# A change to a kernel

A Trainium2 kernel in raw Bass. Each change is traced through the code before it is run; then its result is given, and at the end why.

## The inputs

From the reference program:

~~~python
D_MODEL = 1024
BATCH = 1
SEQ = 1024
DEPTH = 2
DEC_BATCH = 8
DEC_SEQ = 4
PAST_LEN = 8192
PAGE_SIZE = 128
HEAD_DIM = 64
A_HEADS = 8
A_KV_HEADS = 2
CMP_LEN = 32
CMP_STRIDE = 16
CMP_HID = 128
SEL_BLOCK = 64
N_SEL = 16
SWA_WIN = 512
B_HEADS = 4
DILATIONS = ((128, 1), (512, 4), (2048, 16))
C_HEADS = 16
C_KV_HEADS = 4
NUM_BUCKETS = 32
MAX_DISTANCE = 2048
Q_BLOCK = 128
RMS_EPS = 1e-6
NEG = -1e30
TINY = 1e-30
FORCE = 1e9
N_EVEN = (DEPTH + 1) // 2
N_ODD = DEPTH // 2
A_WIDTH = A_HEADS * HEAD_DIM
B_WIDTH = B_HEADS * HEAD_DIM
C_WIDTH = C_HEADS * HEAD_DIM
KV_A = A_KV_HEADS * HEAD_DIM
KV_C = C_KV_HEADS * HEAD_DIM
BIAS_HEADS = A_HEADS + len(DILATIONS) * B_HEADS
EVEN_SIZES = (A_WIDTH, 2 * KV_A, 2 * KV_A, 2 * KV_A, 3 * A_HEADS, A_WIDTH) + (3 * B_WIDTH,) * len(DILATIONS) + (B_WIDTH,)
ODD_SIZES = (C_WIDTH, KV_C, KV_C, C_HEADS, C_WIDTH)
EVEN_IN = sum(EVEN_SIZES)
ODD_IN = sum(ODD_SIZES)
F32 = jnp.float32
kernel_name = 'nsa_dilated_fox_hybrid_step'
def setup_inputs(seed: int = 0) -> dict:
    key = jax.random.key(seed)
    keys = iter(jax.random.split(key, 32))
    n_pages = PAST_LEN // PAGE_SIZE
    n_pool = (5 * DEC_BATCH * n_pages + 3) // 4
    def nrm(shape, scale=1.0):
        return scale * jax.random.normal(next(keys), shape, F32)
    page_table = jax.random.permutation(next(keys), n_pool)[:DEC_BATCH * n_pages].reshape(DEC_BATCH, n_pages).astype(jnp.int32)
    return {
        'x_prompt': nrm((BATCH, SEQ, D_MODEL)),
        'x_sample': nrm((DEC_BATCH, DEC_SEQ, D_MODEL)),
        'cache_nsa': nrm((N_EVEN, n_pool, PAGE_SIZE, 4, A_KV_HEADS, HEAD_DIM)),
        'cache_nsa_win': nrm((N_EVEN, DEC_BATCH, min(SWA_WIN, PAST_LEN), 2, A_KV_HEADS, HEAD_DIM)),
        'cache_dil_w128': nrm((N_EVEN, DEC_BATCH, min(DILATIONS[0][0], PAST_LEN), 2, B_HEADS, HEAD_DIM)),
        'cache_dil_w512': nrm((N_EVEN, DEC_BATCH, min(DILATIONS[1][0], PAST_LEN), 2, B_HEADS, HEAD_DIM)),
        'cache_dil_w2048': nrm((N_EVEN, DEC_BATCH, min(DILATIONS[2][0], PAST_LEN), 2, B_HEADS, HEAD_DIM)),
        'cache_fox': nrm((N_ODD, n_pool, PAGE_SIZE, 2, C_KV_HEADS, HEAD_DIM)),
        'cache_fox_logf': jax.nn.log_sigmoid(2.0 + nrm((N_ODD, n_pool, PAGE_SIZE, C_HEADS))),
        'page_table': page_table,
        'rel_bias': nrm((NUM_BUCKETS, BIAS_HEADS), 0.5),
        'norm_e': 1.0 + nrm((N_EVEN, D_MODEL), 0.05),
        'w_in_e': nrm((N_EVEN, D_MODEL, EVEN_IN), D_MODEL ** -0.5),
        'cmp_pe': nrm((N_EVEN, 2, CMP_LEN, HEAD_DIM), 0.1),
        'cmp_w1': nrm((N_EVEN, 2, CMP_LEN * HEAD_DIM, CMP_HID), (CMP_LEN * HEAD_DIM) ** -0.5),
        'cmp_w2': nrm((N_EVEN, 2, CMP_HID, HEAD_DIM), CMP_HID ** -0.5),
        'w_out_e': nrm((N_EVEN, A_WIDTH + B_WIDTH, D_MODEL), (A_WIDTH + B_WIDTH) ** -0.5),
        'norm_o': 1.0 + nrm((N_ODD, D_MODEL), 0.05),
        'w_in_o': nrm((N_ODD, D_MODEL, ODD_IN), D_MODEL ** -0.5),
        'b_f': 2.0 + nrm((N_ODD, C_HEADS), 0.1),
        'w_out_o': nrm((N_ODD, C_WIDTH, D_MODEL), C_WIDTH ** -0.5),
        'norm_f': 1.0 + nrm((D_MODEL,), 0.05),
    }
def setup_inputs(seed=0):
    import zlib
    import numpy as np
    out = dict(_drawn_inputs(seed))
    spreads = {}
    factors = {'cache_nsa': 3.221, 'cmp_pe': 4.245}
    for name, (base, spread) in spreads.items():
        noise = np.random.default_rng([zlib.crc32(name.encode()), seed]).standard_normal(out[name].shape)
        drawn = base * np.exp(spread * noise) if base else spread * noise
        out[name] = jnp.asarray(drawn.astype(out[name].dtype))
    for name, factor in factors.items():
        out[name] = (out[name] * factor).astype(out[name].dtype)
    return out
~~~

## The kernel

This version passes the check below. Parts that the changes do not touch are left out, as marked.

~~~python
import math
from contextlib import ExitStack, contextmanager
import numpy as np
import concourse.bass as bass
from concourse import mybir
F32 = mybir.dt.float32
ALU = mybir.AluOpType
ACT = mybir.ActivationFunctionType
AX = mybir.AxisListType
ds = bass.ds
D_MODEL = 1024
SEQ = 1024
DEC_BATCH = 8
# ... lines 14 to 21 left out
CMP_LEN, CMP_STRIDE, CMP_HID = 32, 16, 128
# ... lines 23 to 27 left out
N_TOK = DEC_BATCH * DEC_SEQ
N_ALL = SEQ + N_TOK
TILES = SEQ // 128
BIAS_HEADS = A_HEADS + 3 * B_HEADS
N_PAGES = PAST // PAGE
N_POOL = (5 * DEC_BATCH * N_PAGES + 3) // 4
SCALE = HD ** -0.5
QA, KCMP, VCMP, KSEL, VSEL, KWIN, VWIN, GA, ZA, B0 = 0, 512, 640, 768, 896, 1024, 1152, 1280, 1304, 1816
# ... lines 36 to 40 left out
CMP_OUT = [(8 * N_PAGES - 1), (SEQ // CMP_STRIDE - 1)]
# ... lines 42 to 110 left out
    def sem(n):
        held.append(nc.alloc_semaphore(f"{name}_{n}"))
        return held[-1]
# ... lines 114 to 117 left out
    for src, dst in ((E.cache_nsa_win, E.o_win_sample), (E.cache_dil_w128, E.o_dil0_sample), (E.cache_dil_w512, E.o_dil1_sample),
                     (E.cache_dil_w2048, E.o_dil2_sample)):
# ... lines 120 to 122 left out
def project(nc, E, name, sources, gain, weights, out, width, chunks, tail, with_chunk=None):
    KT = D_MODEL // 128
    with ExitStack() as s:
        sb = lambda n, sh: s.enter_context(nc.sbuf_tensor(f"{name}_{n}", sh, F32))
        sem = s.enter_context(signals(nc, name))
        PS = E.PS
        xT = sb("xT", [128, KT, N_ALL])
# ... lines 130 to 136 left out
        x_in, x_free, sumsq, mean, root, normed, turned, xt_done = map(sem, (
            "x_in", "x_free", "sumsq", "mean", "root", "normed", "turned", "xt_done"))
        w_free, prod, evac, g_in, junk = map(sem, ("w_free", "prod", "evac", "g_in", "junk"))
        w_in = [sem("w_in0"), sem("w_in1")]
        stored = [sem(f"stored{t}") for t in range(TILES + 1)]
# ... lines 142 to 149 left out
                def body(i, n):
                    sp.wait_ge(x_free, i + 1)
                    sp.dma_start(x[0:n, :], sources(i, n)).then_inc(x_in, 16)
# ... lines 153 to 155 left out
                def body(i, n):
                    act.wait_ge(x_in, 16 * i + 16)
                    nc.scalar.activation(sq[0:n, :], x[0:n, :], ACT.Square, accum_out=st[0:n, 0:1]).then_inc(sumsq, 1)
                    act.wait_ge(mean, i + 1)
                    nc.scalar.activation(st[0:n, 2:3], st[0:n, 1:2], ACT.Sqrt).then_inc(root, 1)
# ... lines 161 to 179 left out
                def body(i, n):
                    pe.wait_ge(normed, i + 1)
                    pe.sem_inc(junk, 1)
                    for k in range(KT):
                        last = nc.tensor.transpose(PS[:, k * n:(k + 1) * n], xn[0:n, k * 128:(k + 1) * 128], E.ident[0:n, 0:n])
                    last.then_inc(turned, 1)
# ... lines 186 to 199 left out
                def body(c, c2, half, n):
                    sp.wait_ge(w_free, c + 1)
                    sp.dma_start(w[:, half, :, 0:n],
                                 weights[:, ds(c * width, n)].rearrange("(k p) n -> p k n", p=128)).then_inc(w_in[half], 16)
                    if with_chunk and n == width:
                        with_chunk(sp, E, c)
# ... lines 206 to 227 left out
                def body(c, c2, half, n):
                    for t in range(TILES + 1):
                        dve.wait_ge(prod, c * (TILES + 1) + t + 1)
                        dve.sem_inc(junk, 1)
                        dve.wait_ge(stored[t], c * 16 + 16)
                        bank = (half * (TILES + 1) + t) % 6
                        nc.vector.tensor_copy(o[0:size(t), t, 0:n], PS[0:size(t), bank * 512:bank * 512 + n]).then_inc(evac, 1)
# ... lines 235 to 239 left out
                def body(c, c2, half, n):
                    for t in range(TILES + 1):
                        act.wait_ge(evac, c * (TILES + 1) + t + 7)
                        act.dma_start(out[t * 128:t * 128 + size(t), ds(c * width, n)], o[0:size(t), t, 0:n]).then_inc(stored[t], 16)
# ... lines 244 to 246 left out
def make_bias_rows(nc, E):
    kinds = [(0, 0, 8), (1, 0, 8), (2, 8, 4), (3, 12, 4), (4, 16, 4)]
    n = 1152
    with ExitStack() as s:
        sb = lambda nm, sh: s.enter_context(nc.sbuf_tensor(f"rows_{nm}", sh, F32))
# ... lines 252 to 254 left out
        cmp_b = sb("cmp", [128, 8, 120])
        sem = s.enter_context(signals(nc, "rows"))
        loaded, prod, copied, stored = map(sem, ("loaded", "prod", "copied", "stored"))
        cuts = [(0, 512), (512, 1024), (1024, n)]
        with nc.Block() as block:
            @block.sync
            def _(sp):
# ... lines 262 to 264 left out
                at = 0
# ... lines 266 to 292 left out
def prompt_pairs(nc, E, name, pairs):
    NPAIR = len(pairs)
    with ExitStack() as s:
        sb = lambda n, sh: s.enter_context(nc.sbuf_tensor(f"{name}_{n}", sh, F32))
        sem = s.enter_context(signals(nc, name))
        PS = E.PS
# ... lines 299 to 305 left out
        S = sb("S", [128, 4, 2, 1024])
# ... lines 307 to 312 left out
        (score, s_free, limit, prob, turned, value, oT_ok, fin_mm, fin_ok, stored, junk, prep_mm, prep_ok, masked, rd_ok) = map(sem, (
            "score", "s_free", "limit", "prob", "turned", "value", "oT_ok", "fin_mm", "fin_ok", "stored", "junk", "prep_mm", "prep_ok",
            "masked", "rd_ok"))
        copied = [sem("copied0"), sem("copied1")]
# ... lines 317 to 323 left out
        units, unit_at = [], []
# ... lines 325 to 365 left out
        def groups(i):
            per = -(-count[i] // 4)
# ... lines 368 to 370 left out
        def prep_slots(p, n):
# ... lines 372 to 375 left out
            at = 2 * n if n < twice else n + twice
            return [x for x in [at] if x < total_], [at + 1] if n < twice else []
        with nc.Block() as block:
            @block.sync
            def _(sp):
                def load(p):
# ... lines 382 to 452 left out
            def _(pe):
                def hold(signal, value_):
                    if value_ > 0:
                        pe.wait_ge(signal, value_)
                        pe.sem_inc(junk, 1)
# ... lines 458 to 461 left out
                def prepare(p, j):
# ... lines 463 to 477 left out
                    else:
                        h, c, w = x
                        hold(b_in[u], 16 * 2 * (p // 2 + 1))
                        at = c - (1024 - width[p])
# ... lines 482 to 496 left out
                def turn(i):
                    p, n = steps[i]
                    kw = KW[p]
                    at = -1
                    for g, h, j0, nb in groups(i):
                        if h != at:
                            hold(prob, 2 * i + h + 1)
                            at = h
# ... lines 505 to 526 left out
                def finish(p, half):
                    bank6()
                    done["fin"] += 1
                    hold(oT_ok, 2 * p + half + 1)
                    for i in range(4):
                        last = nc.tensor.transpose(PS[:, PREP + 128 * i:PREP + 128 * i + 128], oT[:, half, 128 * i:128 * i + 128], E.ident[:])
                    last.then_inc(fin_mm, 1)
# ... lines 534 to 555 left out
            def _(dve):
                V = nc.vector
                def hold(signal, value_):
                    if value_ > 0:
                        dve.wait_ge(signal, value_)
                        dve.sem_inc(junk, 1)
# ... lines 562 to 607 left out
                def copies(i):
                    p, n = steps[i]
                    for g, h, j0, nb in groups(i):
                        if g % 2:
                            dve.wait_ge(turned, g + 1)
                            V.tensor_copy(pT[0:KW[p], i % 2, h, 128 * j0:128 * (j0 + nb)], t_at(g, KW[p], 0, 128 * nb)).then_inc(copied[1], 1)
                def finish(p, half):
                    u = p % 2
                    x = o[:, u, 4 * half:4 * half + 4]
                    hold(fin_mm, 2 * p + half + 1)
                    V.tensor_scalar(rd[:], x[:, :, :, HD + 1], TINY, None, ALU.max)
                    dve.drain()
                    V.reciprocal(rd[:], rd[:])
                    dve.drain()
                    V.tensor_tensor(x[:, :, :, 0:HD], PS[:, PREP:PREP + 512].rearrange("p (n h d) -> p n h d", n=4, h=2),
                                    rd[:].unsqueeze(3).to_broadcast([128, 4, 2, HD]), ALU.mult).then_inc(fin_ok, 1)
# ... lines 624 to 635 left out
            def _(act):
                def prepare(p, j):
# ... lines 638 to 643 left out
                    if kind == "q":
                        nc.scalar.activation(qT[:, u, 512 * x:512 * x + 512], PS[:, PREP:PREP + 512], ACT.Copy, scale=SCALE).then_inc(prep_ok, 1)
# ... lines 646 to 651 left out
                def probs(i):
                    p, n = steps[i]
                    act.wait_ge(limit, i + 1)
                    for h in range(2):
                        x = S[:, i % 4, h, 0:length[i]]
                        nc.scalar.activation(x, x, ACT.Exp, bias=st[:, i % 4, h:h + 1], accum_out=o[:, p % 2, n, h, HD + 1:HD + 2]).then_inc(prob, 1)
                def copies(i):
                    p, n = steps[i]
                    for g, h, j0, nb in groups(i):
                        if g % 2 == 0:
                            act.wait_ge(turned, g + 1)
                            nc.scalar.activation(pT[0:KW[p], i % 2, h, 128 * j0:128 * (j0 + nb)], t_at(g, KW[p], 0, 128 * nb), ACT.Copy).then_inc(copied[0], 1)
# ... lines 664 to 673 left out
                for i, (p, n) in enumerate(steps):
                    early, late = prep_slots(p + 1, n)
                    copies(i)
# ... lines 677 to 680 left out
                    if n == 4:
                        half_out(p, 0)
                    if p and n == 0:
                        half_out(p - 1, 1)
# ... lines 685 to 861 stand in the diff
    CT = P * C
    W = P * 128
    GT = sum(halves)
    new = new_kv is not None
# ... lines 866 to 868 left out
    with ExitStack() as s:
        sb = lambda n, sh: s.enter_context(nc.sbuf_tensor(f"{name}_{n}", sh, F32))
        sem = s.enter_context(signals(nc, name))
        PS = E.PS
        q_rows = sb("q_rows", [N_TOK, H * HD])
        q_pairs = sb("q_pairs", [N_TOK, P, R, 2 * HD])
        q = sb("q", [128, P, DEC_BATCH, C])
# ... lines 876 to 879 left out
        S = sb("S", [128, NT, CT])
# ... lines 881 to 900 left out
        (q_in, q_paired, q_turned, q_copied, zeroed, oh_in, oh_free, bias_mm, bias_ok, b_in, b_free, new_in, new_free, v_new_in, v_new_free,
         mx_ok, mx_T, diag_ok, m_all, shifted, expd, sums, den, o_ok, oT_ok, oT_in, o_done, stored, step_ok, sel_in, sel_mm, sel_free,
         pn_ok, ranked, sel_out, junk) = map(sem, (
# ... lines 904 to 906 left out
        k_in, k_free, v_in, v_free, k_turned, k_copied, scored, s_free = (
            [sem(f"{n}{j}") for j in range(NH)] for n in
            ("k_in", "k_free", "v_in", "v_free", "k_turned", "k_copied", "scored", "s_free"))
        uses = [NG + (new and j == 0) for j in range(NH)]
        def groups(eng, body, peel=False):
# ... lines 912 to 992 left out
        with nc.Block() as block:
# ... lines 994 to 1006 left out
                    def body(g, last):
                        for j in range(NH):
                            sp.wait_ge(k_free[j], b * NG + g + 1)
                            sp.sem_inc(junk, 1)
                            load_k(sp, b, g, j, kb[j], k_in[j])
# ... lines 1012 to 1019 left out
                    def body(g, last):
                        for j in range(NH):
                            pool.wait_ge(v_free[j], b * NG + g + 1)
                            pool.sem_inc(junk, 1)
                            load_v(pool, b, g, j, vb[j], v_in[j])
                    groups(pool, body)
            @block.tensor
            def _(pe):
                def hold(signal, value):
                    pe.wait_ge(signal, value)
                    pe.sem_inc(junk, 1)
# ... lines 1031 to 1037 left out
                with pe.Fori(0, DEC_BATCH) as b:
                    def turn(j, buf, n):
                        for i in range(n):
                            for p in range(P):
                                last = nc.tensor.transpose(PS[:, kt_bank(j) + (p * n + i) * 128:kt_bank(j) + (p * n + i) * 128 + 128],
                                                           buf[:, i, p * 128:p * 128 + 128], E.ident[:])
                        last.then_inc(k_turned[j], 1)
# ... lines 1045 to 1058 left out
                    def body(g, last):
                        for j in range(NH):
                            hold(k_in[j], 16 * loads[j] * (b * NG + g + 1))
                            turn(j, kb[j], halves[j])
                            pe.drain().then_inc(k_free[j], 1)
                        for j in range(NH):
                            score(j, halves[j], b * uses[j] + (new and j == 0) + g)
# ... lines 1066 to 1101 left out
                    def body(g, last):
                        for j in range(NH):
                            hold(v_in[j], 16 * loads[j] * (b * NG + g + 1))
                            value(vb[j], halves[j], new + g * GT + sum(halves[:j]), not new and j == 0, last and j == NH - 1)
                            pe.drain().then_inc(v_free[j], 1)
# ... lines 1107 to 1112 left out
                def hold(signal, value):
                    dve.wait_ge(signal, value)
                    dve.sem_inc(junk, 1)
# ... lines 1116 to 1138 left out
                    def body(g, last):
                        for j in range(NH):
                            use = b * uses[j] + (new and j == 0) + g
                            tile = g * GT + sum(halves[:j])
                            take_fox(j, halves[j], tile, use) if fox else take(j, halves[j], new + tile, use)
# ... lines 1144 to 1220 left out
                    def body(g, last):
                        for j in range(NH):
                            copy(j, halves[j], b * uses[j] + (new and j == 0) + g)
# ... lines 1224 to 1234 left out
def paged_attention(nc, E, name, src, q0, P, R, new_kv, pool, column, bias, out, select=None):
# ... lines 1236 to 1238 left out
    W = P * 128
    H = 2 * P * R
    UP = 4
    GP = 8
# ... lines 1243 to 1249 left out
    with ExitStack() as s:
        sb = lambda n, sh: s.enter_context(nc.sbuf_tensor(f"{name}_{n}", sh, F32))
        sem = s.enter_context(signals(nc, name))
        PS = E.PS
# ... lines 1254 to 1258 left out
        S = sb("S", [128, NT, CT])
# ... lines 1260 to 1347 left out
        kv = sb("kv", [128, N_PAGES, 2 * W])
        with nc.Block() as block:
            @block.sync
            def _(sp):
                with sp.Fori(0, DEC_BATCH) as b:
# ... lines 1353 to 1362 left out
                    for g in range(GROUPS):
                        sp.wait_ge(kv_free[g], b + 1)
                        sp.sem_inc(junk, 1)
                        _, pages = nc.values_load_multi_w_load_instructions(E.page_table[ds(b, 1), g * GP:(g + 1) * GP], engines=(sp.engine,),
                                                                            min_val=0, max_val=N_POOL - 1)
# ... lines 1368 to 1379 left out
            def _(pe):
                def hold(signal, value):
                    pe.wait_ge(signal, value)
                    pe.sem_inc(junk, 1)
# ... lines 1384 to 1388 left out
                with pe.Fori(0, DEC_BATCH) as b:
                    def turn(u):
                        n = UP if u else 1
                        if u % 2 == 1:
                            hold(kv_in[(u - 1) // 2], 16 * GP * (b + 1))
                        for i in range(n):
                            x = kv[:, (u - 1) * UP + i, :] if u else new[:]
                            for p in range(P):
                                a = (u % 2) * 1024 + (p * n + i) * 128
                                last = nc.tensor.transpose(PS[:, a:a + 128], x[:, p * 128:p * 128 + 128], E.ident[:])
                        last.then_inc(k_turned, 1)
# ... lines 1400 to 1456 left out
            def _(dve):
                V = nc.vector
                def hold(signal, value):
                    dve.wait_ge(signal, value)
                    dve.sem_inc(junk, 1)
# ... lines 1462 to 1465 left out
                with dve.Fori(0, DEC_BATCH) as b:
# ... lines 1467 to 1516 left out
                    V.tensor_scalar(diag[0:CT, :], E.ident[0:CT, 0:CT], m[:, 1:2], None, ALU.mult).then_inc(diag_ok, 1)
# ... lines 1518 to 1550 left out
                    dve.wait_ge(stored, 16 * (b + 1))
                    dve.sem_inc(junk, 1)
            @block.scalar
            def _(act):
                with act.Fori(0, DEC_BATCH) as b:
# ... lines 1556 to 1558 left out
                        nc.scalar.activation(kT[:, u % 2, :, 0:n * 128],
                                             PS[:, (u % 2) * 1024:(u % 2) * 1024 + P * n * 128].rearrange("d (p k) -> d p k", p=P), ACT.Copy).then_inc(k_copied, 1)
                    for g in range(GROUPS + 1):
                        t, n = (1 + (g - 1) * GP, GP) if g else (0, 1)
                        act.wait_ge(shifted, (GROUPS + 1) * b + g + 1)
# ... lines 1564 to 1584 stand in the diff
    sample_attention(nc, E, "s_cmp", E.HE, QA, 1, 4, None, 1, [4],
                     loader(lambda b: E.kc_s[b].rearrange("(i p) w -> p i w", p=128)),
                     loader(lambda b: E.vc_s[b].rearrange("(i p) w -> p i w", p=128)), [1],
                     ("table", E.c_oh_cmp, 0), E.OA[0], rank=True)
    pool = E.cache_nsa[0].rearrange("n p x g d -> n p (x g d)")
    paged_attention(nc, E, "s_sel", E.HE, QA, 1, 4, (KSEL, VSEL), pool, 256, ("table", E.c_oh_sel, 0), E.OA[1], select=E.select)
    cw = E.cache_nsa_win[0].rearrange("b (i p) x g d -> x b p i (g d)", p=128)
    sample_attention(nc, E, "s_win", E.HE, QA, 1, 4, (KWIN, VWIN), 1, [4],
                     loader(lambda b: cw[0][b]), loader(lambda b: cw[1][b]), [1], ("table", E.c_oh_win, 0), E.OA[2])
    for g, (w, dil) in enumerate(DILATIONS):
# ... lines 1595 to 1603 left out
def gates(nc, E):
    HPB = 8
    with ExitStack() as s:
        sb = lambda n, sh, d=F32: s.enter_context(nc.sbuf_tensor(f"gates_{n}", sh, d))
        sem = s.enter_context(signals(nc, "gates"))
        PS = E.PS
# ... lines 1610 to 1612 left out
        upto, after, seq_upto = sb("upto", [128, 128]), sb("after", [128, 128]), sb("seq_upto", [N_TOK, N_TOK])
# ... lines 1614 to 1620 left out
        (cin, zeroed, absd, exp_ok, one_ok, ln_ok, lf_ok, sums, c_ok, turned, neg_ok, out, l_in, l_free, l_turned, lt_ok, summed,
         d_ok, stored, junk, dma_ok, table_in) = map(sem, (
# ... lines 1623 to 1625 left out
        with nc.Block() as block:
            @block.sync
            def _(sp):
                for n in range(TILES):
                    sp.dma_start(f[:, n, :], E.HO[n * 128:n * 128 + 128, FC:ZC]).then_inc(cin, 16)
                sp.wait_ge(zeroed, 1)
# ... lines 1632 to 1643 left out
                for op, os_, c, w, n in rows:
                    sp.dma_start(op.rearrange("a b t x g d -> (a b t) (x g d)"), E.HE[SEQ - n:SEQ, c:c + w]).then_inc(out, 16)
                    v = os_.rearrange("a b t x g d -> (a b) t (x g d)")
                    T = v.shape[1]
                    sp.dma_start(v[:, T - DEC_SEQ:T, :], E.HE[SEQ:N_ALL, c:c + w].rearrange("(b t) w -> b t w", t=DEC_SEQ)).then_inc(out, 16)
# ... lines 1649 to 1741 left out
def mix(nc, E, name, even, weights, x_of, out_of, gain):
    KT = weights.shape[0] // 128
    WZ = KT * 128
    with ExitStack() as s:
        sb = lambda n, sh: s.enter_context(nc.sbuf_tensor(f"{name}_{n}", sh, F32))
        sem = s.enter_context(signals(nc, name))
        PS = E.PS
# ... lines 1749 to 1762 left out
        (w_in, exp_ok, mx_ok, wexp, mixed_ok, turned, mT_ok, prod, y_ok, sumsq, mean, root, stored, junk, ez_free) = map(sem, (
            "w_in", "exp_ok", "mx_ok", "wexp", "mixed_ok", "turned", "mT_ok", "prod", "y_ok", "sumsq", "mean", "root", "stored", "junk", "ez_free"))
# ... lines 1765 to 1771 left out
        with nc.Block() as block:
# ... lines 1773 to 1822 left out
            def _(dve):
# ... lines 1824 to 1828 left out
                def silu(n, h):
# ... lines 1830 to 1896 left out
            def _(pe):
# ... lines 1898 to 1910 left out
                pe.wait_ge(w_in, 16 if even else 32)
                tiles(pe, body)
def load_constants(nc, E, s):
    sb = lambda n, sh: s.enter_context(nc.sbuf_tensor(n, sh, F32))
    E.PS = s.enter_context(nc.psum_tensor("PS", [128, 4096], F32))
    E.ident, E.flip, E.causal, E.same_half = (sb(n, [128, 128]) for n in ("ident", "flip", "causal", "same_half"))
    E.tabx = sb("tabx", [33, BIAS_HEADS])
    E.ones = sb("ones", [128, 128])
    E.halves = sb("halves", [2, 128])
    E.spread = sb("spread", [8, 128])
    E.group_of = sb("group_of", [64, 4])
    E.half_of = sb("half_of", [64, 4])
    E.c_all = sb("c_all", [128, TILES, C_HEADS])
    cin, table = s.enter_context(nc.semaphore("constants_in")), s.enter_context(nc.semaphore("table_in"))
    E.states = s.enter_context(nc.semaphore("states"))
# ... lines 1926 to 1941 left out
    E.HE, E.HO = dram("HE", (N_ALL, EVEN_IN)), dram("HO", (N_ALL, ODD_IN))
    E.rows = dram("bias_rows", (29, 1152))
    E.cmp_rows = dram("cmp_rows", (8, 128, 120))
    E.kc_p, E.vc_p = dram("kc_p", (CMP_OUT[1] + 1, 128)), dram("vc_p", (CMP_OUT[1] + 1, 128))
    E.kc_s, E.vc_s = dram("kc_s", (DEC_BATCH, CMP_OUT[0] + 1, 128)), dram("vc_s", (DEC_BATCH, CMP_OUT[0] + 1, 128))
    E.decay = dram("decay", (DEC_BATCH, 128, C_HEADS * N_PAGES))
    E.new_bias = dram("new_bias", (N_TOK, C_HEADS * 4))
    E.neg_c = dram("neg_c", (C_HEADS, SEQ))
    E.OA = [dram(f"OA{i}", (N_ALL, A_HEADS * OW)) for i in range(3)]
    E.OB = [dram(f"OB{i}", (N_ALL, B_HEADS * OW)) for i in range(3)]
    E.OC = dram("OC", (N_ALL, C_HEADS * OW))
    E.select = dram("select", (DEC_BATCH, 8, 2 * N_PAGES))
    E.H1 = dram("H1", (N_ALL, D_MODEL))
def pair(kind, src, q, k, v, out, o, bias, first, kv, shared, order=1):
    return dict(kind=kind, src=src, q=q, k=k, v=v, out=out, o=o, bias=bias, first=first, kv=kv, shared=shared, order=order)
def even_pairs(E):
    pairs = []
    for name, kind, k0, v0, out, bias, first in (("cmp", "cmp", 0, 0, E.OA[0], 0, lambda n: n),
                                                 ("win", "rows", KWIN, VWIN, E.OA[2], 0, lambda n: max(0, n - 4)),
                                                 ("sel", "rows", KSEL, VSEL, E.OA[1], 8, lambda n: 0)):
# ... lines 1962 to 1964 left out
    for g, (kind, first, order) in enumerate((("rows", lambda n: max(0, n - 1), 1), ("rows", lambda n: n - n % 2, 4), ("halves", lambda n: n, 16))):
        at = B0 + 768 * g
        for x in range(B_HEADS // 2):
            c = at + 128 * x
            pairs.append(pair(kind, E.HE, c, c + 256, c + 512, E.OB[g], 2 * x * OW, 16 + 4 * g + 2 * x, first, (g, x), False, order))
    return pairs
# ... lines 1971 to 1973 left out
def program(nc, E):
    with ExitStack() as s:
        scratch(nc, E)
        load_constants(nc, E, s)
        make_bias_rows(nc, E)
        rows = lambda ap: ap.rearrange("a t d -> (a t) d")
        either = lambda p, q: lambda i, n: rows(p)[ds(i * 128, n), :] if n == 128 else rows(q)
# ... lines 1981 to 1987 stand in the diff
        project(nc, E, "odd", h1, E.norm_o, E.w_in_o[0], E.HO, 368, 7, 0)
        gates(nc, E)
        prompt_pairs(nc, E, "fox", odd_pairs(E))
        pool = E.cache_fox[0].rearrange("n p x g d -> n p (x g d)")
        paged_attention(nc, E, "s_fox", E.HO, QC, 2, 4, (KC, VC), pool, 0, ("fox",), E.OC)
        mix(nc, E, "out_o", False, E.w_out_o[0], h1, either(E.o_y_prompt, E.o_y_sample), E.norm_f.unsqueeze(0))
        with nc.Block() as block:
            @block.sync
            def _(sp):
                sp.wait_ge(E.states, 16 * 4 * DEC_BATCH)
_INS = ["x_prompt", "x_sample", "cache_nsa", "cache_nsa_win", "cache_dil_w128", "cache_dil_w512", "cache_dil_w2048",
        "cache_fox", "cache_fox_logf", "page_table", "rel_bias", "norm_e", "w_in_e", "cmp_pe", "cmp_w1", "cmp_w2",
        "w_out_e", "norm_o", "w_in_o", "b_f", "w_out_o", "norm_f"]
_OUTS = [
    ("y_prompt", (1, SEQ, D_MODEL)), ("y_sample", (DEC_BATCH, DEC_SEQ, D_MODEL)),
# ... lines 2003 to 2014 left out
    E, arrays = Env(), {}
# ... lines 2016 to 2018 left out
        E.__dict__[name] = nc.dram_tensor(f"in_{name}", a.shape, mybir.dt.from_np(a.dtype), kind="ExternalInput").ap()
# ... lines 2020 to 2028 left out
~~~

## The check

Each version is built for the chip and then run in the instruction-level simulator with its race detector on. The run must end, and the outputs must be finite and agree with the reference within bounds. A version can fail by a data race, a semaphore race, a deadlock, NaN or inf, wrong values, a read of memory that it has not written, or a refusal by the build. The simulator fills memory that was never written with NaN and refuses most reads of bytes that still belong to an earlier tile.

## Change 1, to the kernel above

~~~diff
--- before.py
+++ after.py
@@ -685,177 +685,244 @@
                     for j in late:
                         prepare(p + 1, j)
                 half_out(NPAIR - 1, 1)
-def compress(nc, E, name, NB, pair_tiles, load, loads, out_k, out_v):
-    per = min(8, pair_tiles)
-    GR = pair_tiles // per
-    NCH = pair_tiles * 16
-    NK = NCH - 1
-    VT = -(-NCH // 128)
-    KR = min(128, NCH)
-    EV = 2 * GR
-    w = per * 128
+def compress(nc, E, name):
+    SLOTS = 5
+    units = [(None, 0, 1, CMP_OUT[1])] + [(b, h, 4, 255 + h) for b in range(DEC_BATCH) for h in range(2)]
+    NU = len(units)
+    first_group = [sum(x[2] for x in units[:u]) for u in range(NU + 1)]
+    source = [(u, q) for u in range(NU) for q in range(units[u][2])]
+    n_dma = [4 if units[u][0] is None else 8 for u, q in source]
+    landed = lambda n: 16 * sum(n_dma[x] for x in range(n + 1) if x % SLOTS == n % SLOTS)
+    chunks = lambda u: 64 * units[u][2]
+    start = lambda u: 0 if units[u][1] else 1
+    pages_of = E.cache_nsa[0].rearrange("n p x g d -> n p (x g d)")
     with ExitStack() as s:
         sb = lambda n, sh: s.enter_context(nc.sbuf_tensor(f"{name}_{n}", sh, F32))
         sem = s.enter_context(signals(nc, name))
         PS = E.PS
-        pairs = sb("pairs", [128, GR, per, 2, 256])
-        xT = sb("xT", [128, 2, 2, 8, NCH])
+        pairs = sb("pairs", [128, SLOTS, 4, 2, 256])
+        xT = sb("xT", [128, 2, 2, 2, 8, 257])
         w1 = sb("w1", [128, 2, 16, CMP_HID])
         w2 = sb("w2", [CMP_HID, 2, HD])
         pe_rows, pe_T = sb("pe_rows", [32, 128]), sb("pe_T", [128, 32])
-        pb, npb = sb("pb", [128, 2]), sb("npb", [128, 2])
-        ex, xb = sb("ex", [128, NCH]), sb("xb", [128, NCH])
-        hid = sb("hid", [128, 2, 2, NCH])
-        res = sb("res", [128, 2, VT, 128])
-        (w_in, ready, out_ok, hidden, expd, h_free, silu, made, res_free, stored, junk, setup) = map(sem, (
-            "w_in", "ready", "out_ok", "hidden", "expd", "h_free", "silu", "made", "res_free", "stored", "junk", "setup"))
-        turned, copied = ([sem(f"{n}{l}") for l in range(2)] for n in ("turned", "copied"))
-        p_in = [sem(f"p_in{g}") for g in range(GR)]
-        p_free = [sem(f"p_free{g}") for g in range(GR)]
-        def loop(eng, body):
-            if NB == 1:
-                body(0)
-            else:
-                with eng.Fori(0, NB) as b:
-                    body(b)
-        def copy_turned(eng, b, e, l):
-            kv, gr = e // GR, e % GR
-            eng.wait_ge(turned[l], EV * b + e + 1)
+        pb, hb = sb("pb", [128, 2]), sb("hb", [128, 2])
+        th, xb = sb("th", [128, 2, 2, 256]), sb("xb", [128, 2, 2, 256])
+        hid = sb("hid", [128, 2, 2, 256])
+        res = sb("res", [128, 2, 2, 2, 128])
+        zero = sb("zero", [DEC_BATCH, 128])
+        (w_in, ready, setup, turned, hidden, tanh_ok, x_ok, silu, out_mm, made, junk, zeroed) = map(sem, (
+            "w_in", "ready", "setup", "turned", "hidden", "tanh_ok", "x_ok", "silu", "out_mm", "made", "junk", "zeroed"))
+        copied = [sem(f"copied{l}") for l in range(2)]
+        p_in = [sem(f"p_in{x}") for x in range(SLOTS)]
+        stored = [sem(f"stored{x}") for x in range(2)]
+        zero_out = sem("zero_out")
+        def t_bank(k, l):
+            return 1024 * (k % 2) + 512 * l
+        def copy_turned(eng, u, q, kv, l):
+            k = 2 * (first_group[u] + q) + kv
+            eng.wait_ge(turned, k + 1)
             for g in range(2):
-                dst = xT[64 * l:64 * l + 64, kv, g, :, gr * per * 16:(gr + 1) * per * 16]
-                x = PS[64 * g:64 * g + 64, l * 1024:l * 1024 + w].rearrange("p (n l) -> p l n", l=8)
+                dst = xT[64 * l:64 * l + 64, u % 2, kv, g, :, 1 + 64 * q:65 + 64 * q]
+                x = PS[64 * g:64 * g + 64, t_bank(k, l):t_bank(k, l) + 512].rearrange("p (n l) -> p l n", l=8)
                 last = nc.vector.tensor_copy(dst, x) if l else nc.scalar.activation(dst, x, ACT.Copy)
             last.then_inc(copied[l], 1)
+        def hidden_ps(x, w):
+            v = PS[:, 2048 + 512 * (x % 2):2560 + 512 * (x % 2)].rearrange("p (g n) -> p g n", g=2)
+            return v[:, :, 0:w]
         with nc.Block() as block:
             @block.sync
             def _(sp):
                 sp.dma_start(w1[:], E.cmp_w1[0].rearrange("k (c p) h -> p k c h", p=128)).then_inc(w_in, 16)
                 sp.dma_start(w2[:], E.cmp_w2[0].rearrange("k h d -> h k d")).then_inc(w_in, 16)
                 sp.dma_start(pe_rows[:], E.cmp_pe[0].rearrange("k (c l) d -> (k c) (l d)", l=2)).then_inc(w_in, 16)
-                def body(b):
-                    for g in range(GR):
-                        sp.wait_ge(p_free[g], b + 1)
-                        sp.sem_inc(junk, 1)
-                        load(sp, b, g, pairs[:, g], p_in[g])
-                loop(sp, body)
+                for n, (u, q) in enumerate(source):
+                    b, h = units[u][0], units[u][1]
+                    x = n % SLOTS
+                    if n >= SLOTS:
+                        sp.wait_ge(turned, 2 * (n - SLOTS) + 2)
+                    if b is None:
+                        for i in range(4):
+                            sp.dma_start(pairs[:, x, i], E.HE[256 * i:256 * i + 256, KCMP:KCMP + 256].rearrange("(p l) w -> p l w", l=2)).then_inc(p_in[x], 16)
+                    else:
+                        at = 32 * h + 8 * q
+                        _, pages = nc.values_load_multi_w_load_instructions(E.page_table[b:b + 1, at:at + 8], engines=(sp.engine,),
+                                                                            min_val=0, max_val=N_POOL - 1)
+                        for i in range(8):
+                            sp.dma_start(pairs[64 * (i % 2):64 * (i % 2) + 64, x, i // 2],
+                                         pages_of[ds(pages[i], 1), :, 0:256].rearrange("x (p l) w -> (x p) l w", l=2)).then_inc(p_in[x], 16)
             @block.gpsimd
             def _(pool):
-                def body(b):
-                    pool.wait_ge(made, 2 * (b + 1))
-                    pool.sem_inc(junk, 1)
-                    for kv, out in enumerate((out_k, out_v)):
-                        o = out(b).rearrange("(i p) w -> p i w", p=KR)
-                        pool.dma_start(o, res[0:KR, kv]).then_inc(stored, 16)
-                    pool.wait_ge(stored, 32 * (b + 1))
-                    pool.sem_inc(res_free, 1)
-                loop(pool, body)
+                nc.gpsimd.memset(zero[:], 0.0).then_inc(zeroed, 1)
+                pool.wait_ge(zeroed, 1)
+                for o in (E.kc_s, E.vc_s):
+                    pool.dma_start(o[:, CMP_OUT[0]], zero[:]).then_inc(zero_out, 16)
+                for u, (b, h, _, NK) in enumerate(units):
+                    for kv in range(2):
+                        pool.wait_ge(made, 2 * u + kv + 1)
+                        dst = (E.kc_p, E.vc_p)[kv] if b is None else (E.kc_s, E.vc_s)[kv][b]
+                        at = 255 * h
+                        for i in range(2):
+                            n = min(128, NK - 128 * i)
+                            if n > 0:
+                                pool.dma_start(dst[at + 128 * i:at + 128 * i + n], res[0:n, u % 2, kv, i]).then_inc(stored[u % 2], 16)
+                pool.wait_ge(zero_out, 32)
+                for x in range(2):
+                    pool.wait_ge(stored[x], sum(32 if units[u][0] is None else 64 for u in range(NU) if u % 2 == x))
             @block.tensor
             def _(pe):
+                def hold(signal, value_):
+                    if value_ > 0:
+                        pe.wait_ge(signal, value_)
+                        pe.sem_inc(junk, 1)
+                def turn(u, j):
+                    q, kv = j // 2, j % 2
+                    n = first_group[u] + q
+                    k = 2 * n + kv
+                    if kv == 0:
+                        hold(p_in[n % SLOTS], landed(n))
+                    for l in range(2):
+                        hold(copied[l], k - 1)
+                    for l in range(2):
+                        for i in range(4):
+                            at = t_bank(k, l) + 128 * i
+                            last = nc.tensor.transpose(PS[:, at:at + 128], pairs[:, n % SLOTS, i, l, kv * 128:kv * 128 + 128], E.ident[:])
+                    last.then_inc(turned, 1)
+                def out_layer(u, kv):
+                    x = 2 * u + kv
+                    NK = units[u][3]
+                    hold(silu, x + 1)
+                    hold(made, x - 1)
+                    for i in range(2):
+                        n = min(128, NK - 128 * i)
+                        for g in range(2):
+                            if n > 0:
+                                at = 3072 + 512 * kv + 128 * i + 64 * g
+                                last = nc.tensor.matmul(PS[0:n, at:at + 64], hid[:, kv, g, 128 * i:128 * i + n], w2[:, kv, :], start=True, stop=True)
+                    last.then_inc(out_mm, 1)
+                def hidden_layers(u):
+                    NK = units[u][3]
+                    a = start(u)
+                    after = {8 * j + 1: j for j in range(2 * units[u + 1][2])} if u + 1 < NU else {}
+                    for kv in range(2):
+                        x = 2 * u + kv
+                        for l in range(2):
+                            hold(copied[l], 2 * first_group[u + 1] - 1 + kv)
+                        hold(tanh_ok, x - 1)
+                        hold(x_ok, x - 1)
+                        for g in range(2):
+                            for c in range(16):
+                                at = a + c // 8
+                                last = nc.tensor.matmul(hidden_ps(x, NK)[:, g], w1[:, kv, c, :], xT[:, u % 2, kv, g, c % 8, at:at + NK],
+                                                        start=(c == 0), stop=(c == 15))
+                                if g == 1 and c == 15:
+                                    last.then_inc(hidden, 1)
+                                j = after.get(32 * kv + 16 * g + c)
+                                if j is not None:
+                                    turn(u + 1, j)
+                            if g == 0 and x:
+                                out_layer((x - 1) // 2, (x - 1) % 2)
                 pe.wait_ge(w_in, 48)
-                nc.tensor.transpose(PS[:, 0:32], pe_rows[:], E.ident[0:32, 0:32]).then_inc(setup, 1)
-                pe.wait_ge(ready, 1)
+                nc.tensor.transpose(PS[:, 2048:2080], pe_rows[:], E.ident[0:32, 0:32]).then_inc(setup, 1)
+                turn(0, 0)
+                turn(0, 1)
+                hold(ready, 1)
                 for kv in range(2):
                     for c in range(16):
-                        last = nc.tensor.matmul(PS[:, 512 * (kv + 1):512 * (kv + 1) + 1], w1[:, kv, c, :],
+                        last = nc.tensor.matmul(PS[:, 3072 + 512 * kv:3073 + 512 * kv], w1[:, kv, c, :],
                                                 pe_T[:, kv * 16 + c:kv * 16 + c + 1], start=(c == 0), stop=(c == 15))
                 last.then_inc(setup, 1)
-                pe.wait_ge(ready, 2)
-                def body(b):
-                    for kv in range(2):
-                        for gr in range(GR):
-                            if kv == 0:
-                                pe.wait_ge(p_in[gr], 16 * loads * (b + 1))
-                                pe.sem_inc(junk, 1)
-                            for l in range(2):
-                                pe.wait_ge(copied[l], EV * b + kv * GR + gr + 1)
-                                pe.sem_inc(junk, 1)
-                                for i in range(per):
-                                    last = nc.tensor.transpose(PS[:, l * 1024 + i * 128:l * 1024 + i * 128 + 128],
-                                                               pairs[:, gr, i, l, kv * 128:kv * 128 + 128], E.ident[:])
-                                last.then_inc(turned[l], 1)
-                            if kv:
-                                pe.drain().then_inc(p_free[gr], 1)
-                    def hidden_layer(kv, g):
-                        for l in range(2):
-                            pe.wait_ge(copied[l], EV * b + (kv + 1) * GR + 1)
-                            pe.sem_inc(junk, 1)
-                        pe.wait_ge(h_free, 4 * b + 2 * kv + g + 1)
-                        pe.sem_inc(junk, 1)
-                        for c in range(16):
-                            last = nc.tensor.matmul(PS[:, 2048 + 512 * g:2048 + 512 * g + NK], w1[:, kv, c, :],
-                                                    xT[:, kv, g, c % 8, c // 8:c // 8 + NK], start=(c == 0), stop=(c == 15))
-                        last.then_inc(hidden, 1)
-                    def out_layer(kv):
-                        pe.wait_ge(silu, 4 * b + 2 * kv + 3)
-                        pe.sem_inc(junk, 1)
-                        for i in range(VT):
-                            for g in range(2):
-                                o = 3072 + 512 * kv + i * 128 + g * 64
-                                last = nc.tensor.matmul(PS[0:KR, o:o + 64], hid[:, kv, g, i * 128:i * 128 + KR], w2[:, kv, :], start=True, stop=True)
-                        last.then_inc(out_ok, 1)
-                    hidden_layer(0, 0)
-                    hidden_layer(0, 1)
-                    hidden_layer(1, 0)
-                    out_layer(0)
-                    hidden_layer(1, 1)
-                    out_layer(1)
-                loop(pe, body)
+                hold(ready, 2)
+                for u in range(NU):
+                    hidden_layers(u)
+                out_layer(NU - 1, 1)
             @block.vector
             def _(dve):
-                dve.sem_inc(h_free, 2)
-                dve.sem_inc(silu, 1)
-                dve.sem_inc(copied[1], 1)
-                nc.vector.memset(hid[:], 0.0)
-                dve.wait_ge(setup, 1)
-                nc.vector.tensor_copy(pe_T[:], PS[:, 0:32]).then_inc(ready, 1)
-                dve.wait_ge(setup, 2)
+                V = nc.vector
+                def hold(signal, value_):
+                    if value_ > 0:
+                        dve.wait_ge(signal, value_)
+                        dve.sem_inc(junk, 1)
+                def finish(x):
+                    u, kv = x // 2, x % 2
+                    NK = units[u][3]
+                    if x >= 0:
+                        hold(hidden, x + 1)
+                        V.tensor_scalar(xb[:, kv, :, 0:NK], hidden_ps(x, NK), pb[:, kv:kv + 1], None, ALU.add).then_inc(x_ok, 1)
+                        hold(tanh_ok, x + 1)
+                        hold(out_mm, x - 1)
+                        dve.drain()
+                        V.scalar_tensor_tensor(hid[:, kv, :, 0:NK], th[:, kv, :, 0:NK], 1.0, xb[:, kv, :, 0:NK], ALU.add, ALU.mult).then_inc(silu, 1)
+                def leave(x):
+                    u, kv = x // 2, x % 2
+                    NK = units[u][3]
+                    if u >= 2 and kv == 0:
+                        hold(stored[u % 2], 16 * sum(2 if units[y][0] is None else 4 for y in range(u) if y % 2 == u % 2))
+                    hold(out_mm, x + 1)
+                    n = min(128, NK)
+                    m = NK - 128
+                    at = 3072 + 512 * kv
+                    last = V.tensor_copy(res[0:n, u % 2, kv, 0], PS[0:n, at:at + 128])
+                    if m > 0:
+                        last = V.tensor_copy(res[0:m, u % 2, kv, 1], PS[0:m, at + 128:at + 256])
+                    last.then_inc(made, 1)
+                def copies(u, j):
+                    if j == 0 and units[u][1]:
+                        hold(copied[0], 2 * first_group[u])
+                        hold(turned, 2 * first_group[u] + 1)
+                        dve.drain()
+                        V.tensor_copy(xT[:, u % 2, :, :, :, 0:1], xT[:, 1 - u % 2, :, :, :, 256:257])
+                    copy_turned(dve, u, j // 2, j % 2, 1)
+                hold(w_in, 48)
+                hold(setup, 1)
+                V.tensor_copy(pe_T[:], PS[:, 2048:2080])
+                V.tensor_scalar(w2[:], w2[:], 0.5, None, ALU.mult)
+                dve.drain().then_inc(ready, 1)
+                copies(0, 0)
+                copies(0, 1)
+                hold(setup, 2)
                 for kv in range(2):
-                    nc.vector.tensor_copy(pb[:, kv:kv + 1], PS[:, 512 * (kv + 1):512 * (kv + 1) + 1])
+                    V.tensor_copy(pb[:, kv:kv + 1], PS[:, 3072 + 512 * kv:3073 + 512 * kv])
                 dve.drain()
-                nc.vector.tensor_scalar(npb[:], pb[:], -1.0, None, ALU.mult).then_inc(ready, 1)
-                def body(b):
-                    for e in range(EV):
-                        copy_turned(dve, b, e, 1)
-                    for k in range(4):
-                        kv, g = k // 2, k % 2
-                        dve.wait_ge(expd, 4 * b + k + 1)
-                        nc.vector.tensor_scalar(xb[:, 0:NK], PS[:, 2048 + 512 * g:2048 + 512 * g + NK], pb[:, kv:kv + 1], None, ALU.add)
-                        dve.drain().then_inc(h_free, 1)
-                        nc.vector.tensor_scalar(ex[:, 0:NK], ex[:, 0:NK], 1.0, None, ALU.add)
-                        dve.drain()
-                        nc.vector.reciprocal(ex[:, 0:NK], ex[:, 0:NK])
-                        dve.drain()
-                        nc.vector.tensor_tensor(hid[:, kv, g, 0:NK], xb[:, 0:NK], ex[:, 0:NK], ALU.mult).then_inc(silu, 1)
-                        if k == 2:
-                            out_copy(b, 0)
-                    out_copy(b, 1)
-                def out_copy(b, kv):
-                    if kv == 0:
-                        dve.wait_ge(res_free, b + 1)
-                        dve.sem_inc(junk, 1)
-                    dve.wait_ge(out_ok, 2 * b + kv + 1)
-                    dve.sem_inc(junk, 1)
-                    nc.vector.tensor_copy(res[0:KR, kv].rearrange("p i w -> p (i w)"), PS[0:KR, 3072 + 512 * kv:3072 + 512 * kv + VT * 128]).then_inc(made, 1)
-                dve.sem_inc(res_free, 1)
-                loop(dve, body)
+                V.tensor_scalar(hb[:], pb[:], 0.5, None, ALU.mult)
+                dve.drain().then_inc(ready, 1)
+                for u in range(NU):
+                    last = u + 1 == NU
+                    J = 0 if last else 2 * units[u + 1][2]
+                    for kv in range(2):
+                        x = 2 * u + kv
+                        for j in range(4 * kv, 4 * kv + 4):
+                            if j < J:
+                                copies(u + 1, j)
+                            if j % 4 == 0 and x:
+                                finish(x - 1)
+                            if j % 4 == 2 and x:
+                                leave(x - 1)
+                finish(2 * NU - 1)
+                leave(2 * NU - 1)
             @block.scalar
             def _(act):
-                act.sem_inc(copied[0], 1)
-                for g in range(GR):
-                    act.sem_inc(p_free[g], 1)
+                def curve(x):
+                    u, kv = x // 2, x % 2
+                    NK = units[u][3]
+                    if x >= 2:
+                        act.wait_ge(silu, x - 1)
+                        act.sem_inc(junk, 1)
+                    act.wait_ge(hidden, x + 1)
+                    nc.scalar.activation(th[:, kv, :, 0:NK], hidden_ps(x, NK), ACT.Tanh, bias=hb[:, kv:kv + 1], scale=0.5).then_inc(tanh_ok, 1)
+                copy_turned(act, 0, 0, 0, 0)
+                copy_turned(act, 0, 0, 1, 0)
                 act.wait_ge(ready, 2)
-                def body(b):
-                    for e in range(EV):
-                        copy_turned(act, b, e, 0)
-                    for k in range(4):
-                        kv, g = k // 2, k % 2
-                        act.wait_ge(hidden, 4 * b + k + 1)
-                        act.sem_inc(junk, 1)
-                        act.wait_ge(silu, 4 * b + k + 1)
-                        act.sem_inc(junk, 1)
-                        nc.scalar.activation(ex[:, 0:NK], PS[:, 2048 + 512 * g:2048 + 512 * g + NK], ACT.Exp,
-                                             bias=npb[:, kv:kv + 1], scale=-1.0).then_inc(expd, 1)
-                loop(act, body)
+                act.sem_inc(junk, 1)
+                for u in range(NU):
+                    J = 0 if u + 1 == NU else 2 * units[u + 1][2]
+                    for kv in range(2):
+                        x = 2 * u + kv
+                        for j in range(4 * kv, 4 * kv + 4):
+                            if j < J:
+                                copy_turned(act, u + 1, j // 2, j % 2, 0)
+                            if j % 4 == 0 and x:
+                                curve(x - 1)
+                curve(2 * NU - 1)
 def sample_attention(nc, E, name, src, q0, P, R, new_kv, NG, halves, load_k, load_v, loads, bias, out, select=None, rank=False):
     fox = bias[0] == "fox"
     C = 8 * R
@@ -1564,21 +1631,6 @@
                         nc.scalar.activation(S[:, t:t + n, :], S[:, t:t + n, :], ACT.Exp).then_inc(expd, 1)
                     act.wait_ge(step_ok, b + 1)
                     act.dma_start(out[ds(SEQ + b * 4, 4), :].rearrange("t (h w) -> h t w", w=OW), o[:]).then_inc(stored, 16)
-def run_compress(nc, E):
-    pool = E.cache_nsa[0].rearrange("n p x g d -> n p (x g d)")
-    def load_pages(eng, b, g, tile, signal):
-        for i in range(16):
-            if i % 8 == 0:
-                _, pages = nc.values_load_multi_w_load_instructions(E.page_table[ds(b, 1), 16 * g + i:16 * g + i + 8], engines=(eng.engine,),
-                                                                    min_val=0, max_val=N_POOL - 1)
-            page = pages[i % 8]
-            eng.dma_start(tile[64 * (i % 2):64 * (i % 2) + 64, i // 2],
-                          pool[ds(page, 1), :, 0:256].rearrange("x (p l) w -> (x p) l w", l=2)).then_inc(signal, 16)
-    def load_prompt(eng, b, g, tile, signal):
-        for i in range(4):
-            eng.dma_start(tile[:, i], E.HE[256 * i:256 * i + 256, KCMP:KCMP + 256].rearrange("(p l) w -> p l w", l=2)).then_inc(signal, 16)
-    compress(nc, E, "cmp_p", 1, 4, load_prompt, 4, lambda b: E.kc_p, lambda b: E.vc_p)
-    compress(nc, E, "cmp_s", DEC_BATCH, 32, load_pages, 16, lambda b: E.kc_s[b], lambda b: E.vc_s[b])
 def run_sample_even(nc, E):
     def loader(x):
         return lambda eng, b, g, half, tile, signal: eng.dma_start(tile[:], x(b)).then_inc(signal, 16)
@@ -1981,7 +2033,7 @@
         h1 = lambda i, n: E.H1[ds(i * 128, n), :]
         x_in = either(E.x_prompt, E.x_sample)
         project(nc, E, "even", x_in, E.norm_e, E.w_in_e[0], E.HE, 512, 8, 280, shift_states)
-        run_compress(nc, E)
+        compress(nc, E, "cmp")
         prompt_pairs(nc, E, "pa", even_pairs(E))
         run_sample_even(nc, E)
         mix(nc, E, "out_e", True, E.w_out_e[0], x_in, h1, None)
~~~

### Trace

1. The diff, in order.
   - `compress` loses its `load`/`out` arguments and walks `units`: one prompt unit, then 16 half-sequence units.
   - Tiles: `pairs` [128,5,4,2,256], `xT` [128,2,2,2,8,257], `th`, `xb`, `hid`, `res`, `zero`, `hb`.
   - Semaphores: `turned`, `copied[2]`, `p_in[5]`, `stored[2]`, `tanh_ok`, `x_ok`, `silu`, `out_mm`, `made`, `zero_out`.
   - PSUM: transposes in banks 0-3, hidden layers in 4-5, output layers in 6-7.
   - SP, Pool, PE, DVE and ACT bodies are unrolled; exp and reciprocal become Tanh.
   - `run_compress` goes, and `program` calls `compress(nc, E, "cmp")`.

2. Space per partition: `pairs` 40960, `xT` 65792, `w1` 16384, `th`+`xb` 8192, `hid` 4096, `res` 4096, small tiles about 1.7 KB, near 141 KB. The removed sample version had 65536 for `pairs` and 65536 for `xT` plus the rest, so this one is smaller.

3. Chunk indexing. `copy_turned` writes columns `1 + 64 * q:65 + 64 * q`. The prompt has `start` 1 and NK 63, so it reads columns 1..63 and 2..64, all written. A first half reads 1..255 and 2..256. A second half has `start` 0 and NK 256: 0..255 and 1..256. Column 0 comes from column 256 of the other slot, which is chunk 255. Output rows are 0..254 and 255..510, and row 511 is zeroed from `zero`. Every sample row is written once.

4. Loads. `landed(n)` sums the DMAs of one slot: n=0 gives 64, n=1 gives 128, n=5 gives 64+128=192 on slot 0. Can two loads of a slot share the count in flight? SP waits `turned >= 2 * (n - SLOTS) + 2`, which follows both transposes of n-5, and those followed its full `p_in`. For n=64, `turned >= 120` means k=119, the second transpose of group 59. No overlap.

5. Transpose banks. Step k uses banks 2(k%2)+l. `hold(copied[l], k - 1)` means copies through k-2 are done. k=2 waits 1, k=129 waits 128. ACT reads l=0 and DVE l=1, which are different banks.

6. Can a copy overwrite `xT` still being read? Unit u+1 fills the slot unit u-1 used. `turn(u + 1, 0)` is issued inside unit u after all hidden-layer matmuls of u-1, and PE matmuls complete in order, so `turned` covers them. The column copy waits `turned >= 2 * first_group[u] + 1`, the same cover, and `copied[0] >= 2 * first_group[u]` for ACT's half of column 256. A DVE drain covers DVE's own half. The next overwrite of column 256 needs later `copied[1]` counts.

7. Hidden-layer input waits: for u=1, kv=0, `copied >= 2*5-1 = 9` covers k=8, the last K group; kv=1 waits 10. Last unit: first_group[17]=65, so 129 and 130, which matches 130 copies.

8. Deadlock by hand.
   - Start: DVE waits `setup` 1, PE gives it, turns k=0,1, then waits `ready` 1. DVE copies and waits `setup` 2, then gives `ready` 2; ACT has copied k=0,1 before its own wait.
   - u=0, kv=0: turns k=2..5 need copies up to 3, which ACT and DVE make without other waits.
   - u=0, kv=1: k=6 is turned at c=1. DVE then copies it and runs `finish(0)`, which needs `curve(0)`; ACT reaches that after the same copy. `silu` 1 releases `out_layer(0,0)`.
   - u=1, kv=0: the column copy needs `copied[0]` 10, given by ACT's j=7, and `turned` 11, given at index 1.
   - Last unit: J=0, so only `finish` and `leave` remain, then x=33. `made` ends at 34. No cycle.

9. Buffers at x. `hid` and `th` are indexed by kv. `hold(out_mm, x - 1)` frees `hid` of x-2, and ACT's `silu >= x - 1` frees `th`. PE rewrites hidden bank x%2 after `tanh_ok` and `x_ok` reach x-1, so both readers of x-2 are done. `made >= x - 1` frees the output bank. The drain stands between the write of `xb` and its use.

10. `res`: `stored` gets 2 increments of 16 for the prompt and 4 for a sample unit. Unit 2 waits 32, unit 4 waits 96. Pool's last waits are 32+8*64=544 and 8*64=512, matching the DMAs issued.

11. Accumulation: g=0 and g=1 share a hidden bank, and g=1's start clears bits only after g=0 has stopped. Interleaved transposes and output matmuls go to other banks. Output groups are single matmuls, so a cleared bit loses no data.

12. Arithmetic: `hid` is (tanh(x/2)+1)*x, and `w2` is halved before `ready`. That equals silu. `hb` is half of `pb`, used with scale 0.5.

13. Do ACT and DVE collide? `curve(x)` and `finish(x)` both wait `hidden >= x + 1` before reading the same bank. The removed code made DVE wait `expd`. The Trainium skill's PSUM page says two readers on different engines in one bank and quadrant at the same time do raise a collision on the chip. These are reads only, with no conflicting bytes; whether the simulator's check counts read against read is not shown. This stays open as a risk.

14. Who writes `kc_p` row 63? The removed code stored KR=64 rows, with row 63 zero from `memset(hid)`. The new code stores 63 rows, and `zero` goes only to `kc_s` and `vc_s`. The prompt reader's width `KW` is in left-out lines; `cmp_b` of 120 columns would fit 64 keys. No printed line reads row 63, so this is a second open risk.

15. Weighing: the waits, counts and indices close, the column carried between halves included; `hold(turned, 2 * first_group[u] + 1)`, `hold(copied[0], 2 * first_group[u])` and the DVE drain close that riskiest new access. The shared PSUM read and the unwritten row 63 remain as possible failures, neither decided by a printed line. The forecast is a pass, with moderate confidence.

Verdict before the run: it passes the check (chance of passing: 62 in 100).

### Result

The version failed with a data race.

~~~text
PsumBankConflict: PSUM bank conflict (core 0): DVE READ(PS) and the earlier Activation READ(PS) both use PSUM bank 4, partitions 0-31, and nothing orders them: the earlier instruction is Activation instruction #114 and engine DVE is only synchronized with Activation instructions through #109.
Prior Instruction I-13210 : ACT Activation wait:S[cmp_hidden]>=1 out=[dt.float32@cmp_th_set:[[1024, 128], [256, 2], [1, 63]]] in=[dt.float32@PS_set+2048:[[4096, 128], [256, 2], [1, 63]], dt.float32@cmp_hb_set:[[2, 128], [1, 1]], 0.5, 0] func=ActivationFunctionType.Tanh  update:S[cmp_tanh_ok]++1
Current Instruction I-12303 : DVE TensorScalarPtr out=[dt.float32@cmp_xb_set:[[1024, 128], [256, 2], [1, 63]]] in=[dt.float32@PS_set+2048:[[4096, 128], [256, 2], [1, 63]], dt.float32@cmp_pb_set:[[2, 128], [1, 1]]] op0=AluOpType.add reverse0=False op1=AluOpType.bypass reverse1=False apply_transpose=False is_tensor_scalar_addr=False is_scalar_tensor_tensor=False is_tensor_tensor_scan=False negate_second_output=False  update:S[cmp_x_ok]++1
~~~

## Trying a fix

Step 13 found this. In PSUM bank 4 (`PS` column 2048), DVE's `xb` read follows only `hidden`, while ACT's Tanh, Activation #114, reads it too; DVE is synchronized through #109. Moving the existing `tanh_ok` wait before the `xb` read orders each pair in both hidden banks.

~~~diff
--- before.py
+++ after.py
@@ -848,6 +848,6 @@
                     if x >= 0:
                         hold(hidden, x + 1)
+                        hold(tanh_ok, x + 1)
                         V.tensor_scalar(xb[:, kv, :, 0:NK], hidden_ps(x, NK), pb[:, kv:kv + 1], None, ALU.add).then_inc(x_ok, 1)
-                        hold(tanh_ok, x + 1)
                         hold(out_mm, x - 1)
                         dve.drain()
~~~

`tanh_ok` at `x + 1` means ACT has finished reading the bank before DVE starts, and PE already waits for both readers before rewriting it. No count changes. `curve(x)` waits for `silu` only from `finish(x - 2)`, so the earlier wait adds no cycle. The remaining risk is row 63 of `kc_p` and `vc_p`, which the old code wrote with zeros; a reader of 64 rows in left-out lines would meet NaN. A pass is more likely. Chance of passing: 70 in 100.

The patched version passed the check.

The run confirms that the moved `tanh_ok` wait removes the conflict, and no second fault showed; the patched version was not run on a chip. The patch cures the fault. It gives up the overlap of the two PSUM reads, and `hold(hidden, x + 1)` now repeats what `tanh_ok` implies. Making `curve(x)` wait for `x_ok` to reach `x + 1` instead would order the same pair; that was not run. The feared row 63, which rested on left-out lines, failed nothing.

## Why change 1 failed

The deciding rule, from the Trainium skill's PSUM page, is that two engines may not access one bank and quadrant together, reads against reads included. Before the change the `expd` wait stood ahead of DVE's PSUM read, so ACT's Exp had finished with the bank.

A chip would be harmed when the reads overlap: the page reports `PSUM_COLLISION`, status 1004, and colliding readers mostly getting wrong data. This kernel was not run there.

The trace in hindsight. Step 13 found the exact pair, cited the page and noticed the removed wait. It then set the fault aside with "These are reads only, with no conflicting bytes" and left it "open as a risk", and step 15 forecast a pass. A bank conflict needs no conflicting bytes, as the page already says of reads. The printed order of `hold(hidden, x + 1)`, the read and `hold(tanh_ok, x + 1)` leaves the two reads unordered, so printed lines decided the case. Step 15's "the waits, counts and indices close" was therefore false for the waits, and its statement that no printed line decided the shared PSUM read was false too.

Step 9 checked that both readers finish before PE rewrites the bank, but not the readers against each other.

Step 14's row 63 is the same in the patched version: still 63 rows stored and no zero written to `kc_p`. That version passed, so the unwritten row did not trip this check.

To carry over. When a change rewrites the waits around PSUM, check that any two accesses by different engines to one bank and quadrant, two reads included, are ordered by waits, directly or through another engine, or by a draining barrier; a shared wait on the matmul's semaphore does not order its two readers against each other. Where both accesses remain in that bank and quadrant, the order that a removed wait such as `expd` gave must be supplied ahead of the second access, not after it.
